# A change to a kernel

A Trainium2 kernel in raw Bass. Each change is traced through the code before it is run; then its result is given, and at the end why.

## The inputs

From the reference program:

~~~python
D_MODEL = 1024
BATCH = 1
SEQ = 256
DEPTH = 2
ATT_HEADS = 4
ATT_HEAD_DIM = 64
ATT_WIDTH = ATT_HEADS * ATT_HEAD_DIM
DILATED_PATTERNS = ((128, 1), (512, 4), (2048, 16))
POOL_WINDOWS = (2, 4, 8, 16)
POOL_GROUP_DIM = 64
POOL_WIDTH = len(POOL_WINDOWS) * POOL_GROUP_DIM
DN_HEADS = 4
DN_HEAD_DIM = 128
DN_WIDTH = DN_HEADS * DN_HEAD_DIM
DN_CONV = 4
DN_CHUNK = 64
MIX_WIDTH = ATT_WIDTH + POOL_WIDTH + DN_WIDTH
IN_SPLITS = (ATT_WIDTH, ATT_WIDTH, ATT_WIDTH, POOL_WIDTH,
             DN_WIDTH, DN_WIDTH, DN_WIDTH, DN_WIDTH, DN_HEADS, DN_HEADS)
IN_WIDTH = sum(IN_SPLITS)
D_FF = 2816
ROPE_THETA = 10000.0
EPS = 1e-6
kernel_name = "hybrid_dilated_pool_deltanet_macaron"
_drawn_inputs = setup_inputs
def setup_inputs(seed: int = 0) -> dict:
    key = jax.random.key(seed)
    ks = jax.random.split(key, 24)
    nrm = lambda kk, shape, fan_in: jax.random.normal(kk, shape, jnp.float32) * (fan_in ** -0.5)
    gain = lambda kk, shape: 1.0 + 0.05 * jax.random.normal(kk, shape, jnp.float32)
    L = DEPTH
    x = jax.random.normal(ks[0], (BATCH, SEQ, D_MODEL), jnp.float32)
    positions = jnp.broadcast_to(jnp.arange(SEQ, dtype=jnp.int32), (BATCH, SEQ))
    dt = jnp.exp(jax.random.uniform(ks[12], (L, DN_HEADS), jnp.float32,
                                    math.log(1e-3), math.log(1e-1)))
    dt_bias = dt + jnp.log(-jnp.expm1(-dt))
    a_log = jnp.log(jax.random.uniform(ks[11], (L, DN_HEADS), jnp.float32, 1.0, 16.0))
    return {
        "x": x,
        "positions": positions,
        "ffn1_norm": gain(ks[1], (L, D_MODEL)),
        "ffn1_w_gate": nrm(ks[2], (L, D_MODEL, D_FF), D_MODEL),
        "ffn1_w_up": nrm(ks[3], (L, D_MODEL, D_FF), D_MODEL),
        "ffn1_w_down": nrm(ks[4], (L, D_FF, D_MODEL), D_FF),
        "mix_norm": gain(ks[5], (L, D_MODEL)),
        "w_in": nrm(ks[6], (L, D_MODEL, IN_WIDTH), D_MODEL),
        "pool_w": nrm(ks[7], (L, len(POOL_WINDOWS), POOL_GROUP_DIM, POOL_GROUP_DIM), POOL_GROUP_DIM),
        "pool_scale": gain(ks[8], (L, POOL_WIDTH)),
        "dn_conv_w": nrm(ks[9], (L, DN_CONV, 3 * DN_WIDTH), DN_CONV),
        "dn_a_log": a_log,
        "dn_dt_bias": dt_bias,
        "dn_out_norm": gain(ks[13], (L, DN_HEAD_DIM)),
        "w_out": nrm(ks[14], (L, MIX_WIDTH, D_MODEL), MIX_WIDTH),
        "ffn2_norm": gain(ks[15], (L, D_MODEL)),
        "ffn2_w_gate": nrm(ks[16], (L, D_MODEL, D_FF), D_MODEL),
        "ffn2_w_up": nrm(ks[17], (L, D_MODEL, D_FF), D_MODEL),
        "ffn2_w_down": nrm(ks[18], (L, D_FF, D_MODEL), D_FF),
        "final_norm": gain(ks[19], (D_MODEL,)),
    }
def setup_inputs(seed=0):
    import zlib
    import numpy as np
    out = dict(_drawn_inputs(seed))
    spreads = {}
    factors = {}
    for name, (base, spread) in spreads.items():
        noise = np.random.default_rng([zlib.crc32(name.encode()), seed]).standard_normal(out[name].shape)
        drawn = base * np.exp(spread * noise) if base else spread * noise
        out[name] = jnp.asarray(drawn.astype(out[name].dtype))
    for name, factor in factors.items():
        out[name] = (out[name] * factor).astype(out[name].dtype)
    return out
~~~

## The kernel

This version passes the check below. Parts that the changes do not touch are left out, as marked.

~~~python
import math
from contextlib import ExitStack
import numpy as np
import concourse.bass as bass
from concourse import mybir
F32 = mybir.dt.float32
F32R = mybir.dt.float32r
I32 = mybir.dt.int32
ALU = mybir.AluOpType
ACT = mybir.ActivationFunctionType
AX = mybir.AxisListType
P = 128
# ... lines 13 to 17 left out
HALVES = SEQ // P
KT = D_MODEL // P
TILES = D_FF // P
NW = 512
TURN_ORDER = ((0, 0), (1, 0), (0, 1), (1, 1))
ROW_ORDER = ((0, 0), (0, 1), (1, 0), (1, 1))
SPLIT_ORDER = (0, 2, 1, 3, 4, 6, 5, 7)
def quarter_order(layer, n):
    layer, n = layer + n // 3, n % 3
    return ROW_ORDER if layer == DEPTH else TURN_ORDER
def quarter_no(layer, n, c, b):
    return quarter_order(layer, n).index((c, b)) + 1
# ... lines 30 to 49 left out
MIX_SLOTS = [0, 1, 3, 4, 2, 5] + [1, 3, 4, 2, 5, 0] * 2 + [1, 3, 4, 2, 0, 1] + [5, 3, 4, 2, 0, 1, 5, 2]
MIX_PIECES = len(MIX_SLOTS)
assert MIX_PIECES == FIRST_OUT + OUT_PIECES
FFN_PIECES = 3 * TILES
LAYER_PIECES = 2 * FFN_PIECES + MIX_PIECES
MIX_BASE = FFN_PIECES
FFN_BASE = (0, FFN_PIECES + MIX_PIECES)
STAGE_BASE = (FFN_BASE[0], MIX_BASE, FFN_BASE[1])
SLOT_USES_MIX = [MIX_SLOTS.count(s) for s in range(SLOTS)]
# ... lines 59 to 62 left out
def mix_occupant(i):
    for q in range(i - 1, -1, -1):
        if MIX_SLOTS[q] == MIX_SLOTS[i]:
# ... lines 66 to 113 left out
        at = C_POOL + g * (SEQ + P)
# ... lines 115 to 121 left out
    def __init__(self, sem, per_layer, start=0):
        self.sem, self.per_layer, self.start = sem, per_layer, start
    def at(self, layer, n):
        return self.sem, layer * self.per_layer + n + self.start
def build(nc, x, positions, ffn1_norm, ffn1_w_gate, ffn1_w_up, ffn1_w_down, mix_norm, w_in, pool_w,
# ... lines 127 to 129 left out
    with ctx:
# ... lines 131 to 204 left out
        norm_w = VT[:, :, :].rearrange("p h t -> p (h t)")
        low = dec[:, :, :].rearrange("p (g a b) t -> p g a (b t)", g=2, a=2)
        Dsq = qkr[:, 0, :]
        R1, QS = Dm[:, 0:4, :], Dm[:, 4:8, :]
        Yf = PM
        def with_gates(t):
            a, b = (MIX_SLOTS[i] for i in GATE_PIECES)
            return t[:, a:b + 1:b - a, :].rearrange("p s (k c) -> p s k c", k=KT)
        gates_of = gate_raw[:, :, :, :].rearrange("p l k (s e) -> p l s k e", s=2)
        squares = [t[:, :, :].rearrange("p a t -> p (a t)") for t in (gact, hid)]
        bank = [ctx.enter_context(nc.psum_tensor(f"bank{i}", [P, NW], F32)) for i in range(8)]
        acc = [[bank[0], bank[1]], [bank[2], bank[3]]]
        gbank, ubank = [bank[4], bank[6]], [bank[5], bank[7]]
        xbank = ([bank[0], bank[2], bank[1], bank[6]], [bank[4], bank[5], bank[6], bank[7]],
                 [bank[0], bank[2], bank[1], bank[6]])
        rbank = (bank[0], bank[3], bank[0])
        def xt(n, k):
            return xbank[n][k // 2][:, (k % 2) * SEQ:(k % 2 + 1) * SEQ]
        ident = cst[:, C_IDENT:C_IDENT + P]
        tri = cst[:, C_TRI:C_TRI + P]
        neg = cst[:, C_NEG:C_NEG + P]
        ones = cst[:, C_ONES:C_ONES + P]
        att_mask = cst[:, C_ATT:C_ATT + 3 * P]
        ident_made = signal("ident_made")
        x_in = [signal(f"x_in{c}") for c in range(HALVES)]
        masks_in = signal("masks_in")
        rows_in = signal("rows_in")
        small_in = signal("small_in")
# ... lines 233 to 249 left out
        x_new = signal("x_new", 12)
# ... lines 251 to 268 left out
        gates_done = signal("gates_done", 2 * TILES, 2)
# ... lines 270 to 275 left out
        acc_quarter = signal("acc_quarter", 9)
# ... lines 277 to 377 left out
        def cols(ap, layer, first, width=P):
# ... lines 379 to 381 left out
        def mix_piece(t, i):
            if i in GATE_PIECES:
                return t[:, MIX_SLOTS[i], :].rearrange("p (k c) -> p k c", k=KT)[:, :, 0:P]
            return t[:, MIX_SLOTS[i], 0:D_MODEL]
        block = ctx.enter_context(nc.Block())
        @block.sync
        def _(sp):
            for c in range(HALVES):
                sp.dma_start(xr[:, c, :], x[0, c * P:(c + 1) * P, :]).then_inc(x_in[c].sem, 16)
            def load(layer, index, s, src, dst):
                sp.wait_ge(*lo_cast.at(layer, index - SLOTS + 1))
                sp.dma_start(dst, src).then_inc(landed[s].sem, 16)
            def load_tile(layer, f, t, par, first=False):
                gate, up, down = FFN[f]
                base = FFN_BASE[f]
# ... lines 397 to 400 left out
            def load_ffn(layer, f):
                if f == 1:
                    gate, up, down = FFN[f]
                    for s in (3, 4, 0, 1, 5, 2):
                        t, j = divmod(s, 3)
                        last = max(i for i in range(MIX_PIECES) if MIX_SLOTS[i] == s)
# ... lines 407 to 417 left out
            for layer in range(DEPTH):
                load_ffn(layer, 0)
                for i in range(MIX_PIECES):
                    s, q = MIX_SLOTS[i], mix_occupant(i)
                    sp.wait_ge(*lo_cast.at(layer, MIX_BASE + q + 1 if q >= 0
                                           else FFN_BASE[0] + FFN_PIECES - SLOTS + s + 1))
# ... lines 424 to 443 left out
        def _(pool):
# ... lines 445 to 452 left out
            def trig_tables(pause):
# ... lines 454 to 459 left out
                both, turns, tmp, square, poly = qT[:, 0, :], qT[:, 1, :], kT[:, 0, :], kT[:, 1, :], pooled[:, 1, :]
# ... lines 461 to 487 left out
                step(nc.gpsimd.tensor_tensor(square, both, both, ALU.mult))
                series = [(-1.0) ** k / math.factorial(2 * k + 1) for k in range(8)]
                step(nc.gpsimd.tensor_scalar(poly, square, series[7], series[6], ALU.mult, ALU.add))
                for k in range(5, 0, -1):
                    step(nc.gpsimd.tensor_tensor(poly, poly, square, ALU.mult))
                    step(nc.gpsimd.tensor_scalar(poly, poly, series[k], None, ALU.add))
                step(nc.gpsimd.tensor_tensor(poly, poly, square, ALU.mult))
# ... lines 495 to 566 left out
        def _(pe):
            for s, n in ((gates_done, 2), (ups_done, 2), (downs_done, 2)):
# ... lines 569 to 577 left out
                                        cst[0:R_END, C_IDENT:C_IDENT + R_END]).then_inc(prm_turned.sem, 1)
                pe.wait_ge(norms_in.sem, 16 * 2)
                r = slice(2 * DEPTH * KT, 4 * DEPTH * KT)
                nc.tensor.transpose(bank[2][:, DEPTH * P:DEPTH * P + 2 * DEPTH * KT], nrm_rest,
                                    cst[r, C_IDENT + r.start:C_IDENT + r.stop]).then_inc(prm_turned.sem, 1)
            def three(outp, lh, ll, rh, rl, start, stop):
                nc.tensor.matmul(outp, lh, rh, start=start, stop=False)
                nc.tensor.matmul(outp, lh, rl, start=False, stop=False)
                return nc.tensor.matmul(outp, ll, rh, start=False, stop=stop)
            def column_piece(outp, s):
                for k in range(KT):
# ... lines 589 to 598 stand in the diff
                return m
            def turn_quarter(n, c, b):
                for k in range(4 * b, 4 * b + 4):
# ... lines 602 to 610 stand in the diff
            def block_ready(layer, n, j):
                pe.wait_ge(*xl_done.at(layer, 8 * n + j + 1))
            def row_root(layer, n):
                pe.wait_ge(*diag_done.at(layer, 2 * n + 2))
                for c in range(HALVES):
                    m = nc.tensor.matmul(rbank[n][:, c * P:(c + 1) * P], ones, diag[:, c, :], start=True, stop=True)
                m.then_inc(rb_ps.sem, 1)
            def first_pair(layer, f, between):
                n, T, base = 2 * f, f * TILES, FFN_BASE[f]
                def wide(b, s, blocks, wait=False):
                    pe.wait_ge(*hi_cast.at(layer, base + s + 1))
                    for j in blocks:
                        k = SPLIT_ORDER[j]
                        if wait:
                            block_ready(layer, n, j)
                        nc.tensor.matmul(b[:, :], piece(Wh, s)[:, k, :], X[:, k, :, :], start=j == 0, stop=False,
                                         skip_group_check=True)
                def low(b, s, blocks):
                    pe.wait_ge(*lo_cast.at(layer, base + s + 1))
                    for j in blocks:
                        k = SPLIT_ORDER[j]
# ... lines 632 to 638 stand in the diff
                    low(gbank[0], 0, whole).then_inc(gates_done.sem, 1)
# ... lines 640 to 649 stand in the diff
                    wide(gbank[0], 0, right, True)
# ... lines 651 to 657 stand in the diff
                    pe.wait_ge(ident_made.sem, 3)
                    for _ in range(WARM):
                        nc.tensor.matmul(bank[7][:, 0:2 * P], ident, cst[:, C_IDENT:C_FIRST], start=True, stop=True)
                    for c, b in ROW_ORDER:
                        if b == 0:
                            pe.wait_ge(x_in[c].sem, 16)
                        turn_quarter(n, c, b)
# ... lines 665 to 670 stand in the diff
                    first_pair(layer, f, lambda: turn_last(layer, n))
            def att_part(layer, j, ks, ready=None):
                g, c = divmod(j, 2)
                early = j < ATT_EARLY
                pos = 2 * g if early else POS_LATE
                s0, s1, t = MIX_SLOTS[pos], MIX_SLOTS[pos + 1], slice(c * P, (c + 1) * P)
                xh, xl = (X0h, X0l) if early else (Xh, Xl)
                width = WITH_GATES if pos in GATE_PIECES else P
                pair = slice(s0, s1 + 1, s1 - s0)
                b = bank[ATT_BANKS[j]][:, 0:2 * width].rearrange("p (s c) -> p s c", s=2)
                for i in ks:
                    k = SPLIT_ORDER[i]
                    if ready is not None:
                        ready(i)
                    w = slice(k * width, (k + 1) * width)
                    m = three(b, xh[:, k, t], xl[:, k, t], Wh[:, pair, w], Wl[:, pair, w], i == 0, i == KT - 1)
                return m
            def enter_mixer(layer):
                def ready(i):
                    block_ready(layer, 1, i)
                def split(pos):
                    pe.wait_ge(*lo_cast.at(layer, MIX_BASE + pos + 1))
# ... lines 693 to 700 stand in the diff
                split(3)
                att_part(layer, 2, range(0, 4))
                row_root(layer, 1)
                att_part(layer, 2, range(4, 8)).then_inc(att_in.sem, 1)
                for j in range(3, ATT_EARLY):
                    split(j // 2 * 2 + 1)
                    pe.wait_ge(*att_read.at(layer, j - 2))
# ... lines 708 to 717 stand in the diff
                pe.wait_ge(*lo_cast.at(layer, t * 3 + (FFN_BASE[f] + index + 1)))
                pe.wait_ge(*al_done.at(layer, t + f * TILES + 1))
            def down_quarter(par, c, n, first=False, last=False):
                s = 3 * par + 2
                return three(acc[c][n][:, :], aH[:, par, c * P:(c + 1) * P], aL[:, par, c * P:(c + 1) * P],
                             Wh[:, s, n * NW:(n + 1) * NW], Wl[:, s, n * NW:(n + 1) * NW], first, last)
            def down(layer, f, t, par, first=False, index=2):
                down_ready(layer, f, t, index)
                for c in range(HALVES):
                    for n in range(2):
                        m = down_quarter(par, c, n, first)
                m.then_inc(downs_done.sem, 1)
            def last_two(order, ready, quarter, used, before_last=None):
                for j in range(2):
                    ready(j)
                    for c, n in order[0:3]:
                        m = quarter(j, c, n)
                        if j == 1:
                            m.then_inc(acc_quarter.sem, 1)
                if before_last is not None:
                    before_last()
                for j in range(2):
                    quarter(j, 1, 1).then_inc(used.sem, 1)
            def ffn(layer, f):
# ... lines 742 to 748 stand in the diff
                gate_up(layer, f, 3, 1)
                down(layer, f, 2, 0)
                with pe.Fori(1, TILES // 2 - 2) as g:
                    gate_up(layer, f, g * 2 + 2, 0)
                    down(layer, f, g * 2 + 1, 1)
                    gate_up(layer, f, g * 2 + 3, 1)
                    down(layer, f, g * 2 + 2, 0)
                gate_up(layer, f, TILES - 2, 0)
                down(layer, f, TILES - 3, 1)
                gate_up(layer, f, TILES - 1, 1)
                after = (layer, 1) if f == 0 else (layer + 1, 0)
                def ready(j):
                    if j == 0:
                        down_ready(layer, f, TILES - 2)
                    else:
                        pe.wait_ge(*lo_cast.at(layer, (TILES - 1) * 3 + (FFN_BASE[f] + 2 + 1)))
# ... lines 765 to 774 left out
                last_two(quarter_order(*after), ready, quarter, downs_done,
                         (lambda: turn_left(*after)) if after != (DEPTH, 0) else None)
            def mixer(layer):
                def split(i):
                    pe.wait_ge(*lo_cast.at(layer, MIX_BASE + i + 1))
                pe.wait_ge(masks_in.sem, 16)
                enter_mixer(layer)
                def first_piece():
                    s, out = MIX_SLOTS[POS_QK], bank[0][:, 0:SEQ]
# ... lines 784 to 789 left out
                    split(POS_QK)
# ... lines 791 to 793 left out
                for i in range(8):
# ... lines 795 to 798 left out
                    else:
                        split(POS_QK + i)
                        column_piece(bank[i][:, 0:SEQ], MIX_SLOTS[POS_QK + i]).then_inc(proj.sem, 1)
                for h in range(2):
                    split(POS_V + h)
                    pe.wait_ge(*convd.at(layer, 2 + h))
                    column_piece(bank[1 + h][:, 0:SEQ], MIX_SLOTS[POS_V + h]).then_inc(proj.sem, 1)
# ... lines 806 to 812 left out
                for h in (2, 3):
                    if h == 3:
                        sum_squares(3)
                    split(POS_V + h)
                    if h == 2:
                        pe.wait_ge(*convd.at(layer, 8))
                    column_piece(bank[(5 + h) % 8][:, 0:SEQ], MIX_SLOTS[POS_V + h]).then_inc(proj.sem, 1)
                def z_piece(h):
                    split(POS_Z + h)
                    pe.wait_ge(*ln2.at(layer, 2 + h))
                    column_piece(bank[4 + h][:, 0:SEQ], MIX_SLOTS[POS_Z + h]).then_inc(proj.sem, 1)
# ... lines 824 to 852 left out
                split(POS_Z + 2)
                pe.wait_ge(*diff_done.at(layer, 1))
                column_piece(bank[2][:, 0:SEQ], MIX_SLOTS[POS_Z + 2]).then_inc(proj.sem, 1)
# ... lines 856 to 873 left out
                def z_part(ks):
                    s = MIX_SLOTS[POS_Z + 3]
                    split(POS_Z + 3)
# ... lines 877 to 882 left out
                def att_late(j, ks):
                    s0, s1, t = MIX_SLOTS[POS_LATE], MIX_SLOTS[POS_LATE + 1], slice((j % 2) * P, (j % 2 + 1) * P)
                    pair = slice(s0, s1 + 1, s1 - s0)
                    out = bank[ATT_BANKS[j]][:, 0:2 * P].rearrange("p (s c) -> p s c", s=2)
                    split(POS_LATE + 1)
# ... lines 888 to 996 left out
                def out_ready_for(pos):
                    i, k = FIRST_OUT + pos, OUT_ORDER[pos]
                    split(i)
# ... lines 1000 to 1006 left out
                def out_quarter(pos, c, n):
                    s, k = MIX_SLOTS[FIRST_OUT + pos], OUT_ORDER[pos]
# ... lines 1009 to 1096 left out
                last_two(TURN_ORDER, lambda j: out_ready_for(KT - 2 + j), lambda j, c, n: out_quarter(KT - 2 + j, c, n),
# ... lines 1098 to 1105 left out
        def mix_free(i):
            q = mix_occupant(i)
            if q < 0:
                tile, part = divmod(MIX_SLOTS[i], 3)
                return (gates_done, ups_done, downs_done)[part], TILES - 1 + tile
# ... lines 1111 to 1117 left out
        def last_out_use(layer, s):
            return out_used.at(layer, max(k for k in range(OUT_PIECES) if MIX_SLOTS[FIRST_OUT + k] == s) + 1)
        @block.scalar
        def _(act):
            def hi(s):
                return nc.scalar.activation(Wh[:, s, 0:D_MODEL], raw[:, s, :], ACT.Copy).then_inc(hi_cast.sem, 1)
            def hi_mix(layer, i):
                s = MIX_SLOTS[i]
                act.wait_ge(landed[s].sem, layer * landed[s].per_layer
                            + 16 * (SLOT_USES_FFN + MIX_SLOTS[:i].count(s) + 1))
# ... lines 1128 to 1133 left out
            def hi_first(layer, f, s):
                act.wait_ge(*landed_use(layer, f, 0, s))
                if f == 0:
                    tile, part = divmod(s, 3)
                    act.wait_ge(*(gates_done, ups_done, downs_done)[part].at(layer, tile - 1))
# ... lines 1139 to 1141 left out
            def x_ready(layer, n, c, b):
                if layer == 0 and n == 0:
                    act.wait_ge(x_in[c].sem, 16)
                else:
                    act.wait_ge(*x_new.at(layer, 4 * n + quarter_no(layer, n, c, b)))
# ... lines 1147 to 1151 left out
            def norm_final():
                for c in range(HALVES):
                    for b in range(2):
                        act.wait_ge(*x_new.at(DEPTH, 2 * c + b + 1))
                        if c == 1:
                            act.wait_ge(*ss_done.at(DEPTH, b + 1))
                        nc.scalar.activation(squares[b], xr[:, c, b * NW:(b + 1) * NW], ACT.Square, scale=D_MODEL ** -0.5,
                                             accum_out=stat[:, c, b:b + 1]).then_inc(ss_done.sem, 1)
                    if c == 0:
                        inverse(DEPTH, 0, 0)
                inverse(DEPTH, 0, 1)
                act.wait_ge(root_dve.sem, 2)
                act.wait_ge(weighed.sem, 1)
# ... lines 1165 to 1171 stand in the diff
                    nc.scalar.activation(big[:, c, b * NW:(b + 1) * NW], xr[:, c, b * NW:(b + 1) * NW], ACT.Square,
                                         scale=D_MODEL ** -0.5, accum_out=stat[:, c, b:b + 1]).then_inc(ss_done.sem, 1)
                def split(j):
                    k = SPLIT_ORDER[j]
                    if j % 4 >= 2:
                        act.wait_ge(*xl_done.at(layer, 8 * n + j - 1))
                    nc.scalar.activation((X0h if n == 1 else Xh)[:, k, :], xt(n, k), ACT.Copy,
                                         scale=nrm_all[:, n, layer, k:k + 1]).then_inc(xh_done.sem, 1)
                if first:
                    for c, b in ROW_ORDER[0:2]:
                        square(c, b)
                    act.wait_ge(zeroed.sem, 2)
                    act.wait_ge(*turned.at(layer, 3))
                    for j in range(4):
# ... lines 1186 to 1196 stand in the diff
                if first:
                    hi_first(layer, 0, 1)
# ... lines 1199 to 1204 stand in the diff
                act.preload_act_table_set(SILU)
                if first:
                    hi_first(layer, 0, 3)
                    hi_first(layer, 0, 4)
            def gate_low(layer, f, t, par):
                T = t + f * TILES
                act.wait_ge(*gates_done.at(layer, T + 1))
                act.wait_ge(*gsum_done.at(layer, T - 1))
                nc.scalar.activation(low[:, 0, par, :], gbank[par][:, SEQ:], ACT.Copy).then_inc(glow_done.sem, 1)
            def silu(layer, f, t, par):
                T = t + f * TILES
                act.wait_ge(*gate_scaled.at(layer, T + 1))
                nc.scalar.activation(gact[:, par, :], gact[:, par, :], ACT.Silu).then_inc(silu_done.sem, 1)
            def up_low(layer, f, t, par):
# ... lines 1219 to 1221 left out
                nc.scalar.activation(low[:, 1, par, :], ubank[par][:, SEQ:], ACT.Copy).then_inc(ulow_done.sem, 1)
# ... lines 1223 to 1234 left out
            def step(layer, f, t, par, next_use):
                T = t + f * TILES
                s = 3 * (1 - par)
                def cast(j, used):
                    act.wait_ge(*landed_use(layer, f, next_use, s + j))
                    act.wait_ge(*used.at(layer, T))
                    hi(s + j)
                gate_low(layer, f, t, par)
                cast(0, gates_done)
                cast(1, ups_done)
                silu(layer, f, t, par)
                up_low(layer, f, t, par)
# ... lines 1247 to 1254 stand in the diff
                follow(3)
                act.wait_ge(*half_mul.at(layer, f + 1))
                act.wait_ge(*downs_done.at(layer, (f + 1) * TILES - 2))
                nc.scalar.activation(aH[:, 1, 0:P], hid[:, 1, 0:P], ACT.Copy).then_inc(half_ah.sem, 1)
# ... lines 1259 to 1265 stand in the diff
                with act.Fori(1, TILES // 2 - 1) as g:
                    step(layer, f, g * 2, 0, g)
                    step(layer, f, g * 2 + 1, 1, g + 1)
                step(layer, f, TILES - 2, 0, TILES // 2 - 1)
                last_step(layer, f, follow)
            def mixer(layer):
                pieces = ([bank[i] for i in range(8)] + [bank[1], bank[2], bank[7], bank[0]])
                def conv_dst(i):
                    return QK[:, i // 2, i % 2, :] if i < 8 else VT[:, i - 8, :]
                def conv_first(i):
# ... lines 1276 to 1282 left out
                def square(h):
                    act.wait_ge(*conv_act.at(layer, 2 * h + 2))
                    if h >= 3:
                        act.wait_ge(*sumsq.at(layer, h - 2))
                    nc.scalar.activation(sq[:, h % 3, :], QK[:, h, :, :].rearrange("p a t -> p (a t)"),
                                         ACT.Square).then_inc(squared.sem, 1)
# ... lines 1289 to 1341 left out
                for i in range(8):
                    hi_mix(layer, i + 11)
                    conv_first(i)
                    if i >= 1:
                        conv_silu(i - 1)
                        if i % 2 == 0:
                            square(i // 2 - 1)
# ... lines 1349 to 1353 left out
                square(3)
# ... lines 1355 to 1489 left out
                          pool_scale.rearrange("l (r c) -> r l c", c=P)).then_inc(rows_in.sem, 16)
            act.dma_start(prm_rows[R_ONORM:R_ONORM + 1, :, :],
                          dn_out_norm.rearrange("(a l) c -> a l c", a=1)).then_inc(rows_in.sem, 16)
            act.dma_start(pos_i[:, :], positions[0].rearrange("(c p) -> p c", p=P),
                          allow_slow_non_contiguous=True).then_inc(pos_in.sem, 16)
            def mixer_casts(layer):
                return lambda j: hi_mix(layer, (0, 1, None, 2, 3)[j])
            def next_casts(layer):
                def cast(j):
                    if layer < DEPTH - 1:
# ... lines 1500 to 1508 stand in the diff
                enter(layer, 2)
                ffn(layer, 1, next_casts(layer))
            norm_final()
        @block.vector
        def _(dve):
            def lo(s):
                return nc.vector.tensor_tensor(Wl[:, s, 0:D_MODEL], raw[:, s, :], Wh[:, s, 0:D_MODEL].bitcast(F32),
                                               ALU.subtract).then_inc(lo_cast.sem, 1)
            def lo_piece(layer, index, s):
                dve.wait_ge(*hi_cast.at(layer, index + 1))
                lo(s)
            def lo_mix(layer, i):
                if i in GATE_PIECES:
                    dve.wait_ge(*hi_cast.at(layer, MIX_BASE + i + 1))
                    nc.vector.tensor_tensor(mix_piece(Wl, i), piece(raw, MIX_SLOTS[i]), mix_piece(Wh, i).bitcast(F32),
                                            ALU.subtract).then_inc(lo_cast.sem, 1)
                else:
                    lo_piece(layer, MIX_BASE + i, MIX_SLOTS[i])
# ... lines 1527 to 1530 left out
            def variance(layer, n, c):
                st = [stat[:, c, i:i + 1] for i in range(8)]
                dve.wait_ge(*ss_done.at(layer, 4 * n + quarter_no(layer, n, c, 1)))
                nc.vector.tensor_scalar(st[2], st[0], st[1], EPS, ALU.add, ALU.add).then_inc(var_done.sem, 1)
# ... lines 1535 to 1542 left out
            def enter(layer, n, update_quarter=None):
                def split(j):
                    k = SPLIT_ORDER[j]
                    dve.wait_ge(*xh_done.at(layer, 8 * n + j + 1))
                    h, l = (X0h, X0l) if n == 1 else (Xh, Xl)
                    nc.vector.scalar_tensor_tensor(l[:, k, :], xt(n, k), nrm_all[:, n, layer, k:k + 1],
                                                   h[:, k, :].bitcast(F32), ALU.mult, ALU.subtract).then_inc(xl_done.sem, 1)
                def root(c):
                    a, b = refine(layer, n, c)
                    if n == 1:
                        nc.vector.tensor_tensor(stat[:, c, 7:8], a, b, ALU.mult).then_inc(rcol_done.sem, 1)
                    nc.vector.tensor_scalar(diag[:, c, :], ident, a, b, ALU.mult, ALU.mult).then_inc(diag_done.sem, 1)
                if update_quarter is None:
                    dve.wait_ge(norms_turned.sem, 1)
                    nc.vector.tensor_copy(nrm_all[:, 0, :, :].rearrange("p l k -> p (l k)"),
                                          bank[7][:, 0:DEPTH * KT]).then_inc(zeroed.sem, 1)
                    dve.wait_ge(zeroed.sem, 2)
                    for j in range(8):
                        split(j)
                    lo_piece(layer, 0, 0)
                    lo_piece(layer, 1, 1)
                    for c in range(HALVES):
                        variance(layer, n, c)
                    for c in range(HALVES):
# ... lines 1567 to 1586 stand in the diff
                    lo_piece(layer, 2, 3)
            def take_root(layer, n):
                dve.wait_ge(*rb_ps.at(layer, n + 1))
                nc.vector.tensor_copy(rB, rbank[n][:, 0:SEQ]).then_inc(rb_done.sem, 1)
            def gate_sum(layer, f, t, par):
                T = t + f * TILES
                dve.wait_ge(*glow_done.at(layer, T + 1))
                dve.wait_ge(*mul_done.at(layer, T - 1))
                nc.vector.tensor_tensor(gact[:, par, :], gbank[par][:, 0:SEQ], low[:, 0, par, :],
                                        ALU.add).then_inc(gsum_done.sem, 1)
            def up_sum(layer, f, t, par):
                T = t + f * TILES
                dve.wait_ge(*ulow_done.at(layer, T + 1))
                dve.wait_ge(*ah_done.at(layer, T - 1))
                dve.wait_ge(*al_done.at(layer, T - 1))
                nc.vector.tensor_tensor(hid[:, par, :], ubank[par][:, 0:SEQ], low[:, 1, par, :],
                                        ALU.add).then_inc(usum_done.sem, 1)
            def hidden(layer, f, t, par):
                T = t + f * TILES
                dve.wait_ge(*silu_scaled.at(layer, T + 1))
                dve.wait_ge(*usum_done.at(layer, T + 1))
                nc.vector.tensor_tensor(hid[:, par, :], hid[:, par, :], gact[:, par, :],
                                        ALU.mult).then_inc(mul_done.sem, 1)
            def hidden_low(layer, f, t, par):
                T = t + f * TILES
                dve.wait_ge(*ah_done.at(layer, T + 1))
                nc.vector.tensor_tensor(aL[:, par, :], hid[:, par, :], aH[:, par, :].bitcast(F32),
# ... lines 1614 to 1621 stand in the diff
                                          bank[2][:, DEPTH * P:DEPTH * P + 2 * DEPTH * KT])
                    nc.vector.tensor_copy(prm_all[:, :, :], bank[2][:, 0:DEPTH * P]
                                          .rearrange("p (l r) -> p l r", l=DEPTH)[:, :, 0:R_END]).then_inc(prm_copied.sem, 1)
                lo_piece(layer, FFN_BASE[f] + 3, 4)
                if layer == 0 and f == 0:
                    hidden(layer, f, 0, 0)
                    lo_piece(layer, FFN_BASE[f] + 4, 2)
                else:
                    lo_piece(layer, FFN_BASE[f] + 4, 2)
                    hidden(layer, f, 0, 0)
                hidden_low(layer, f, 0, 0)
                lo_piece(layer, FFN_BASE[f] + 5, 5)
            def step(layer, f, t, par):
                s = 3 * (1 - par)
                def cast(j):
                    dve.wait_ge(*hi_cast.at(layer, t * 3 + (FFN_BASE[f] + 3 + j + 1)))
# ... lines 1638 to 1640 left out
                up_sum(layer, f, t, par)
                hidden(layer, f, t, par)
                hidden_low(layer, f, t, par)
                cast(1)
                cast(2)
            def last_step(layer, f, follow):
                T = (f + 1) * TILES
                left, right = slice(0, P), slice(P, SEQ)
                def sum_half(t):
                    return nc.vector.tensor_tensor(hid[:, 1, t], ubank[1][:, t], low[:, 1, 1, t], ALU.add)
                def mul_half(t):
# ... lines 1652 to 1659 stand in the diff
                sum_half(left).then_inc(half_usum.sem, 1)
                dve.wait_ge(*silu_scaled.at(layer, T))
                dve.wait_ge(*half_usum.at(layer, f + 1))
                mul_half(left).then_inc(half_mul.sem, 1)
                sum_half(right).then_inc(usum_done.sem, 1)
                dve.wait_ge(*half_ah.at(layer, f + 1))
                low_half(left).then_inc(half_al.sem, 1)
                dve.wait_ge(*usum_done.at(layer, T))
                mul_half(right).then_inc(mul_done.sem, 1)
                dve.wait_ge(*ah_done.at(layer, T))
                low_half(right).then_inc(al_done.sem, 1)
# ... lines 1671 to 1680 left out
            def ffn(layer, f, follow):
# ... lines 1682 to 1689 left out
                last_step(layer, f, follow)
            def update(layer, part, scale, done):
                def quarter(c, b):
# ... lines 1693 to 1697 left out
                    nc.vector.scalar_tensor_tensor(r, acc[c][b][:, :], scale, r, ALU.mult, ALU.add).then_inc(x_new.sem, 1)
                return quarter
            def mixer(layer):
# ... lines 1701 to 1733 left out
                take_root(layer, 1)
# ... lines 1735 to 1957 left out
            dve.sem_inc(x_new.sem, 4)
# ... lines 1959 to 1961 left out
            def mixer_casts(layer):
                return lambda j: lo_mix(layer, j)
            def next_casts(layer):
                def cast(j):
                    if layer < DEPTH - 1:
                        lo_piece(layer + 1, j, j)
                return cast
            for layer in range(DEPTH):
                enter(layer, 0, None if layer == 0 else update(layer - 1, 2, 0.5, downs_done.at(layer - 1, 2 * TILES)))
                ffn(layer, 0, mixer_casts(layer))
                enter(layer, 1, update(layer, 0, 0.5, downs_done.at(layer, TILES)))
                mixer(layer)
                enter(layer, 2, update(layer, 1, 1.0, out_used.at(layer, OUT_PIECES)))
                ffn(layer, 1, next_casts(layer))
            last = update(DEPTH - 1, 2, 0.5, downs_done.at(DEPTH - 1, 2 * TILES))
            def weigh(b):
                q = slice(b * NW, (b + 1) * NW)
                dve.wait_ge(*x_new.at(DEPTH, 3 + b))
# ... lines 1980 to 1991 left out
            variance(DEPTH, 0, 0)
# ... lines 1993 to 1997 left out
            variance(DEPTH, 0, 1)
# ... lines 1999 to 2018 left out
~~~

## The check

Each version is built for the chip and then run in the instruction-level simulator with its race detector on. The run must end, and the outputs must be finite and agree with the reference within bounds. A version can fail by a data race, a semaphore race, a deadlock, NaN or inf, wrong values, a read of memory that it has not written, or a refusal by the build. The simulator fills memory that was never written with NaN and refuses most reads of bytes that still belong to an earlier tile.

## Change 1, to the kernel above

~~~diff
--- before.py
+++ after.py
@@ -589,10 +589,12 @@
                     m = three(outp, piece(Wh, s)[:, k, :], piece(Wl, s)[:, k, :], Xh[:, k, :], Xl[:, k, :],
                               k == 0, k == KT - 1)
                 return m
-            def wide_piece(b, s, layer, index):
+            def wide_piece(b, s, layer, index, between=None):
                 pe.wait_ge(*hi_cast.at(layer, index + 1))
                 for k in range(KT):
                     nc.tensor.matmul(b[:, :], piece(Wh, s)[:, k, :], X[:, k, :, :], start=k == 0, stop=False)
+                if between is not None:
+                    between()
                 pe.wait_ge(*lo_cast.at(layer, index + 1))
                 for k in range(KT):
                     m = nc.tensor.matmul(b[:, SEQ:], piece(Wl, s)[:, k, :], Xh[:, k, :], start=False, stop=k == KT - 1)
@@ -602,9 +604,9 @@
                     m = nc.tensor.transpose(xt(n, k)[:, c * P:(c + 1) * P], xr[:, c, k * P:(k + 1) * P], ident)
                 m.then_inc(turned.sem, 1)
             def turn_left(layer, n):
-                pe.wait_ge(*x_new.at(layer, 4 * n + 2))
-                turn_quarter(n, 0, 0)
-                turn_quarter(n, 1, 0)
+                for c in range(HALVES):
+                    pe.wait_ge(*x_new.at(layer, 4 * n + c + 1))
+                    turn_quarter(n, c, 0)
             def turn_last(layer, n):
                 pe.wait_ge(*x_new.at(layer, 4 * n + 4))
                 turn_quarter(n, 1, 1)
@@ -632,7 +634,7 @@
                         m = nc.tensor.matmul(b[:, SEQ:], piece(Wl, s)[:, k, :], Xh[:, k, :], start=False, stop=j == KT - 1,
                                              skip_group_check=True)
                     return m
-                whole, left, right = range(KT), range(4), range(4, KT)
+                whole, early_two, late_two, left, right = range(KT), range(2), range(2, 4), range(4), range(4, KT)
                 if between is None:
                     wide(gbank[0], 0, whole, True)
                     wide(ubank[0], 1, whole)
@@ -640,10 +642,11 @@
                     low(ubank[0], 1, whole).then_inc(ups_done.sem, 1)
                 else:
                     pe.wait_ge(*gsum_done.at(layer, T - 1))
-                    wide(gbank[0], 0, left, True)
-                    low(gbank[0], 0, range(2))
+                    wide(gbank[0], 0, early_two, True)
+                    low(gbank[0], 0, early_two)
                     between()
-                    low(gbank[0], 0, range(2, 4))
+                    wide(gbank[0], 0, late_two, True)
+                    low(gbank[0], 0, late_two)
                     pe.wait_ge(*mul_done.at(layer, T - 1))
                     wide(ubank[0], 1, left)
                     low(ubank[0], 1, left)
@@ -651,7 +654,6 @@
                     low(gbank[0], 0, right).then_inc(gates_done.sem, 1)
                     wide(ubank[0], 1, right)
                     low(ubank[0], 1, right).then_inc(ups_done.sem, 1)
-                row_root(layer, n)
             def enter_ffn(layer, f):
                 n = 2 * f
                 if layer == 0 and f == 0:
@@ -665,6 +667,7 @@
                         if (c, b) == (0, 1):
                             turn_norms()
                     first_pair(layer, f, None)
+                    row_root(layer, n)
                 else:
                     pe.wait_ge(*x_new.at(layer, 4 * n + 3))
                     turn_quarter(n, 0, 1)
@@ -693,8 +696,9 @@
                 pe.wait_ge(*x_new.at(layer, 4 + 3))
                 turn_quarter(1, 0, 1)
                 split(1)
-                att_part(layer, 0, range(0, 4), ready)
+                att_part(layer, 0, range(0, 2), ready)
                 turn_last(layer, 1)
+                att_part(layer, 0, range(2, 4), ready)
                 att_part(layer, 1, range(0, 4))
                 att_part(layer, 0, range(4, 8), ready).then_inc(att_in.sem, 1)
                 att_part(layer, 1, range(4, 8)).then_inc(att_in.sem, 1)
@@ -708,10 +712,10 @@
                     if j // 2 * 2 in GATE_PIECES:
                         pe.wait_ge(*gate_lo.at(layer, 1))
                     att_part(layer, j, range(KT)).then_inc(att_in.sem, 1)
-            def gate_up(layer, f, t, par, index=0):
+            def gate_up(layer, f, t, par, index=0, between=None):
                 T = t + f * TILES
                 pe.wait_ge(*gsum_done.at(layer, T - 1))
-                wide_piece(gbank[par], 3 * par, layer, t * 3 + (FFN_BASE[f] + index)).then_inc(gates_done.sem, 1)
+                wide_piece(gbank[par], 3 * par, layer, t * 3 + (FFN_BASE[f] + index), between).then_inc(gates_done.sem, 1)
                 pe.wait_ge(*mul_done.at(layer, T - 1))
                 wide_piece(ubank[par], 3 * par + 1, layer, t * 3 + (FFN_BASE[f] + index + 1)).then_inc(ups_done.sem, 1)
             def down_ready(layer, f, t, index=2):
@@ -742,7 +746,8 @@
                 enter_ffn(layer, f)
                 if layer == 0 and f == 0:
                     turn_params()
-                gate_up(layer, f, 1, 1, index=-1)
+                gate_up(layer, f, 1, 1, index=-1,
+                        between=(lambda: row_root(layer, 2 * f)) if layer or f else None)
                 down(layer, f, 0, 0, first=True, index=4)
                 gate_up(layer, f, 2, 0)
                 down(layer, f, 1, 1)
@@ -1165,7 +1170,7 @@
                 nc.scalar.activation(big[:, 1, 0:NW], big[:, 1, 0:NW], ACT.Copy, scale=stat[:, 1, 7:8]).then_inc(out_act.sem, 1)
                 act.wait_ge(out_act.sem, 1)
                 act.dma_start(out[0, P:SEQ, 0:NW], big[:, 1, 0:NW]).then_inc(out_written.sem, 16)
-            def enter(layer, n):
+            def enter(layer, n, fourth_cast=None):
                 first = layer == 0 and n == 0
                 def square(c, b):
                     x_ready(layer, n, c, b)
@@ -1186,11 +1191,15 @@
                         split(j)
                     hi_first(layer, 0, 0)
                 else:
+                    for c, b in TURN_ORDER[0:2]:
+                        square(c, b)
                     act.wait_ge(*turned.at(layer, 4 * n + 2))
                     for j in range(4):
                         split(j)
-                    for c, b in TURN_ORDER[0:3]:
-                        square(c, b)
+                    if fourth_cast is not None:
+                        fourth_cast()
+                    else:
+                        square(*TURN_ORDER[2])
                 act.wait_ge(*turned.at(layer, 4 * n + 4))
                 for j in range(4, 8):
                     split(j)
@@ -1199,6 +1208,8 @@
                     for c, b in ROW_ORDER[2:4]:
                         square(c, b)
                 else:
+                    if fourth_cast is not None:
+                        square(*TURN_ORDER[2])
                     square(1, 1)
                 for c in range(HALVES):
                     inverse(layer, n, c)
@@ -1247,8 +1258,8 @@
                 hidden_high(layer, f, t, par)
                 cast(2, downs_done)
             def last_step(layer, f, follow):
+                follow(0)
                 gate_low(layer, f, TILES - 1, 1)
-                follow(0)
                 follow(1)
                 silu(layer, f, TILES - 1, 1)
                 up_low(layer, f, TILES - 1, 1)
@@ -1259,7 +1270,6 @@
                 act.wait_ge(*mul_done.at(layer, (f + 1) * TILES))
                 nc.scalar.activation(aH[:, 1, P:], hid[:, 1, P:], ACT.Copy).then_inc(ah_done.sem, 1)
                 act.preload_act_table_set(LN_EXP)
-                follow(4)
             def ffn(layer, f, follow):
                 first_step(layer, f)
                 step(layer, f, 1, 1, 1)
@@ -1500,9 +1510,9 @@
                         hi_first(layer + 1, 0, j)
                 return cast
             for layer in range(DEPTH):
-                enter(layer, 0)
+                enter(layer, 0, (lambda: next_casts(layer - 1)(4)) if layer else None)
                 ffn(layer, 0, mixer_casts(layer))
-                enter(layer, 1)
+                enter(layer, 1, lambda: mixer_casts(layer)(4))
                 mixer(layer)
                 for j in (0, 1, 3, 4):
                     hi_first(layer, 1, j)
@@ -1567,20 +1577,25 @@
                         root(c)
                 else:
                     if n == 2:
-                        lo_piece(layer, STAGE_BASE[n], 0)
+                        for i in range(2):
+                            lo_piece(layer, STAGE_BASE[n] + i, i)
                     for c, b in TURN_ORDER[0:3]:
                         update_quarter(c, b)
-                    lo_piece(layer, STAGE_BASE[n] + 1, 1)
-                    for j in range(4):
+                    for j in range(2):
                         split(j)
                     update_quarter(1, 1)
-                    lo_piece(layer, STAGE_BASE[n] + 2, 3)
+                    for j in range(2, 4):
+                        split(j)
+                    if n == 1:
+                        lo_piece(layer, STAGE_BASE[n] + 2, MIX_SLOTS[2])
                     for j in range(4, 8):
                         split(j)
+                    for c in range(HALVES):
+                        variance(layer, n, c)
                     if n == 1:
                         lo_piece(layer, STAGE_BASE[n] + 3, MIX_SLOTS[3])
-                    for c in range(HALVES):
-                        variance(layer, n, c)
+                    else:
+                        lo_piece(layer, STAGE_BASE[n] + 2, 3)
                     for c in range(HALVES):
                         root(c)
                 if update_quarter is None:
@@ -1614,8 +1629,12 @@
                                         ALU.subtract).then_inc(al_done.sem, 1)
             def first_step(layer, f):
                 gate_sum(layer, f, 0, 0)
-                take_root(layer, 2 * f)
-                up_sum(layer, f, 0, 0)
+                if layer == 0 and f == 0:
+                    take_root(layer, 2 * f)
+                    up_sum(layer, f, 0, 0)
+                else:
+                    up_sum(layer, f, 0, 0)
+                    take_root(layer, 2 * f)
                 if layer == 0 and f == 0:
                     dve.wait_ge(prm_turned.sem, DEPTH + 1)
                     nc.vector.tensor_copy(nrm_all[:, 1:3, :, :].rearrange("p n l k -> p (n l k)"),
@@ -1652,8 +1671,9 @@
                     return nc.vector.tensor_tensor(hid[:, 1, t], hid[:, 1, t], gact[:, 1, t], ALU.mult)
                 def low_half(t):
                     return nc.vector.tensor_tensor(aL[:, 1, t], hid[:, 1, t], aH[:, 1, t].bitcast(F32), ALU.subtract)
+                follow(0)
                 gate_sum(layer, f, TILES - 1, 1)
-                follow(0)
+                follow(1)
                 dve.wait_ge(*ulow_done.at(layer, T))
                 dve.wait_ge(*ah_done.at(layer, T - 2))
                 dve.wait_ge(*al_done.at(layer, T - 2))
~~~

### Trace

1. The hunks in order.
 - `wide_piece` gains `between`, called between the wide and the low matmuls.
 - `turn_left` waits `x_new` per half instead of once for both. It writes `xt` banks and reads `xr`.
 - `first_pair` splits the left half into `early_two` and `late_two`, puts `between()` amid them, and loses its `row_root`.
 - `enter_ffn` calls `row_root` itself for layer 0, f 0.
 - `enter_mixer` splits `att_part(layer, 0, range(0, 4))` around `turn_last`.
 - `gate_up` passes `between`; `ffn` gives `row_root` to tile 1's gate.
 - ScalarE `enter` takes `fourth_cast` and moves squares earlier or later.
 - ScalarE `last_step` puts `follow(0)` before `gate_low` and drops `follow(4)`; the layer loop passes that cast to `enter`.
 - VectorE `enter` reorders the lo casts, splits, quarter (1,1) and variance.
 - VectorE `first_step` swaps `take_root` and `up_sum`, except at layer 0, f 0.
 - VectorE `last_step` calls `follow(0)` earlier and adds `follow(1)`.

2. Are the hi casts still counted in piece order? For the mixer: `follow(0)`, `follow(1)`, `follow(3)` give pieces 0, 1, 2, and `mixer_casts(layer)(4)` gives piece 3 in `enter(layer, 1)`. For layer 1's first ffn: slots 0, 1, 3 in `last_step`, then `next_casts(0)(4)` casts slot 4 in `enter(1, 0)`. `enter(layer, 2)` has no fourth cast, since `for j in (0, 1, 3, 4): hi_first(layer, 1, j)` precedes it. Each dropped `follow(4)` has one replacement, or was empty after the last layer. The order holds.

3. Are the lo casts counted alike? For n = 1, the old `enter` made pieces 1, 2 and 3, and `last_step` made 0. Now `last_step` makes 0 and 1, and `enter` makes 2 (slot `MIX_SLOTS[2]` = 3) and 3 (slot 4). For n = 2, `range(2)` gives 0 and 1, then 2 in slot 3. For n = 0 of layer 1, `follow(0)` and `follow(1)` give 0 and 1, then 2. `first_step` goes on with index 3 in slot 4. The counts agree with the printed lines.

4. Can the earlier `follow(0)` stall? On ScalarE, `hi_mix(layer, 0)` needs slot 0 landed and `gates_done` at `TILES - 1`, which is tile TILES-2's gate. The slot's load waits for that tile's own lo cast, made a step earlier. VectorE's `follow(0)` needs only that hi cast, posted before `gate_low`. VectorE's `follow(1)` needs the hi cast that ScalarE makes after `gate_low` and before `silu`. No cycle appears.

5. Does the new VectorE `enter` close a cycle with the PE? VectorE runs quarters (0,0), (1,0), (0,1), then splits 0 and 1, then (1,1). Split 0 needs `xh_done`, so ScalarE needs `turned` 2, so the PE must finish `turn_left`, which needs `x_new` 1 and 2. Those are already posted. Quarter (1,1) needs the final downs, which the PE issues after `turn_left`. The PE's `early_two` needs `xl_done` for splits 0 and 1 only, then `turn_last` needs quarter 4. ScalarE's splits 2 and 3 wait for `xl_done` of splits 0 and 1. This closes.

6. Which memory does the looser wait in `turn_left` uncover? The old line waited `x_new` at `4 * n + 2`, after both quarters with b = 0. The new one waits `4 * n + 1`, then runs `turn_quarter(n, 0, 0)`. That loops k = 0, 1, 2, 3 and writes `xt(n, k)[:, c * P:(c + 1) * P]`. `xt` picks `xbank[n][k // 2]`, so k = 0, 1 go to the first bank of the row and k = 2, 3 to the second.
 - n = 1: the row begins `bank[4], bank[5]`. These are `gbank[0]` and `ubank[0]`, not accumulators. The looser wait exposes no accumulator.
 - n = 0 and n = 2: the row begins `bank[0], bank[2]`.
 `acc = [[bank[0], bank[1]], [bank[2], bank[3]]]`, so `acc[0][0]` is bank 0 and `acc[1][0]` is bank 2. Quarter (0,0) transposes into both banks.

7. Is bank 2 already read by then? For layer 1, n = 0, `quarter_order(1, 0)` is `TURN_ORDER`: (0,0), (1,0), (0,1), (1,1). VectorE's update does `scalar_tensor_tensor(r, acc[c][b][:, :], ...).then_inc(x_new.sem, 1)`. The initial `dve.sem_inc(x_new.sem, 4)` and the eight quarters of layer 0's n = 1 and 2 make 12; the signal has 12 per layer. The PE's first wait is for 13, met by quarter (0,0) alone, which read bank 0. Quarter (1,0), which reads all 512 columns of bank 2, posts 14.

 So from 13 on, the PE may transpose k = 2 into `bank[2]` columns 0:128 and k = 3 into columns 256:384 while VectorE has not yet read, or is reading, `acc[1][0]`. The PE waits for 14 only afterwards, before `turn_quarter(n, 1, 0)`.

8. Could another wait order them? The PE's route is `last_two(quarter_order(*after), ...)`, with `turn_left(*after)` called before the last quarter for `after = (1, 0)`. Before it the PE increments `acc_quarter` for its own three quarters; those tell VectorE that data is ready and say nothing to the PE about the read. The printed wait inside `turn_left` is the only PE-side edge on that read, and nothing printed after it guards `bank[2]`. In VectorE's queue, (1,0) follows (0,0), so its read can only start about when the PE is released. The Trainium skill's PSUM page says a TensorE write and a VectorE read of one bank and quadrant at the same time are a `PSUM_COLLISION`, not arbitrated; it also says to guard PSUM by bank. The access is unordered even if the cycles miss each other.

9. Is the same met earlier? The mixer's `last_two(TURN_ORDER, ...)` leads to n = 2, with the same `bank[0], bank[2]` row; its last argument is left out, so whether it calls `turn_left(layer, 2)` is not shown. If so, the race is met already in layer 0. The layer 0 to layer 1 call is printed in full either way.

10. Remaining places. With `take_root` after `up_sum`, VectorE waits for `ulow_done` before `rb_done`. If ScalarE's `first_step` ran `silu` before `up_low`, that could be a cycle through `gate_scaled`; its body and the scaling code are left out, so it is not judged. `row_root` in tile 1's gate waits for `diag_done`, which VectorE posts before `first_step`. `rbank` 0 and 2 are bank 0, and the next `down(..., first=True)` comes after `al_done` of tile 0, which follows VectorE's `take_root` in its order. `att_part` of block 0 in three parts keeps `i == 0` as start and `i == KT - 1` as stop.

11. Weighing. The casts and the reordered splits hold by the printed lines. The fault is `turn_left` for n = 0, and for n = 2 if called there: the first wait covers bank 0 while the transposes also write bank 2, still to be read as `acc[1][0]`. It is present on every schedule as a missing order, and the race detector should meet it before any output is compared. A stall in the unseen `first_step` is only possible. The forecast is a data race on a PSUM bank.

Verdict before the run: it fails with a data race (chance of passing: 5 in 100).

### Result

The version failed with a data race.

~~~text
PsumBankConflict: PSUM bank conflict (core 0): PE WRITE(bank2) and the earlier DVE READ(bank2) both use PSUM bank 2, partitions 0-31, and nothing orders them: the earlier instruction is DVE instruction #418 and engine PE is only synchronized with DVE instructions through #417.
Prior Instruction I-7281 : DVE TensorScalarPtr wait:S[acc_quarter]>=5 out=[dt.float32@xr_set+1024:[[2048, 128], [1, 512]]] in=[dt.float32@bank2_set:[[512, 128], [1, 512]], 1, dt.float32@xr_set+1024:[[2048, 128], [1, 512]]] op0=AluOpType.mult reverse0=False op1=AluOpType.add reverse1=False apply_transpose=False is_tensor_scalar_addr=False is_scalar_tensor_tensor=True is_tensor_tensor_scan=False negate_second_output=False  update:S[x_new]++1
Current Instruction I-2475 :  PE Matmult out=[dt.float32@bank2_set:[[512, 128], [1, 128]]] in=[dt.float32@cst_set:[[2656, 128], [1, 128]], dt.float32@xr_set+256:[[2048, 128], [1, 128]]] start_tensor_calc=True stop_tensor_calc=True is_transpose=True tile_size=(128, 128) tile_position=(0, 0) 
~~~

## Trying a fix

Steps 6 to 9 found this fault. The earlier DVE read of `bank2_set` at `xr_set+1024` is quarter (1,0), #418; the PE transpose reads `xr_set+256`, so k = 2. `acc_quarter` >= 5 points to layer 0's mixer exit, n = 2. PE needs 418, knows 417.

~~~diff
--- before.py
+++ after.py
@@ -606,5 +606,5 @@
             def turn_left(layer, n):
                 for c in range(HALVES):
-                    pe.wait_ge(*x_new.at(layer, 4 * n + c + 1))
+                    pe.wait_ge(*x_new.at(layer, 4 * n + (c + 1 if n == 1 else 2)))
                     turn_quarter(n, c, 0)
             def turn_last(layer, n):
~~~

For n = 0 and n = 2 both accumulator reads now precede the transposes into banks 0 and 2; the half-by-half wait stays for n = 1, whose banks 4 and 5 hold no accumulator. Both `x_new` posts come before VectorE's first split, so the stricter wait adds no cycle, and no count changes. The remaining risk is a hidden stall from `up_sum` before `take_root`, if ScalarE's left-out `first_step` runs `silu` before `up_low`. A pass is more likely than not. Chance of passing: 78 in 100.

The patched version passed the check.

The run confirms that waiting for both quarters at n = 0 and 2 removes the race and that no stall was hidden behind it; it does not show a chip's behaviour, since the patched version was not run on one. The patch gives up the per-half wait for n = 0 and 2 and keeps it for n = 1.

## Why change 1 failed

The rule that decides the case, in the message and on the Trainium skill's PSUM page, is that a TensorE write and a VectorE read of one bank and quadrant must be ordered. Before the change, the single wait for `4 * n + 2` in `turn_left` covered the reads of both accumulator banks. A chip can be harmed: collision error, wrong reads, or overwritten sums (not run).

The trace in hindsight. Steps 6 to 8 decided it. Step 9 left open, for want of the mixer's last argument, whether `turn_left` also runs for n = 2; the message settles that it does, so the fault is met before the layer 0 to layer 1 call that step 7 worked through. The patched version keeps step 10's order of `take_root` after `up_sum`, and that doubt about a stall closes under the simulator. Step 10 rested on left-out `first_step` lines and said so.

To carry over. When one wait that covers several PSUM reads is split into smaller waits, list every PSUM bank that TensorE writes after each of them, and check that each count covers the other engines' earlier accesses to those banks.
